# A change to a kernel

A Trainium2 kernel in Tile. Each change is traced through the code before it is run; then its result is given, and at the end why.

## The inputs

From the reference program:

~~~python
D_MODEL = 2048
BATCH = 1
SEQ = 256
DEPTH = 1
HEAD_DIM = 128
MIX_WIDTH = D_MODEL
A_HEADS = MIX_WIDTH // (2 * HEAD_DIM)
B_HEADS = MIX_WIDTH // (2 * HEAD_DIM)
A_WIDTH = A_HEADS * HEAD_DIM
B_WIDTH = B_HEADS * HEAD_DIM
DIFF_DIM = HEAD_DIM // 2
IN_WIDTH = 3 * A_WIDTH + 3 * B_WIDTH
DILATED_CONFIGS = ((128, 1), (512, 4), (2048, 16))
ROPE_THETA = 500000.0
ROPE_FRACTION = 4
D_FF = ((-(-8 * D_MODEL // 3) + 255) // 256) * 256
Q_BLOCK = 128
RMS_EPS = 1e-6
SUBLN_EPS = 1e-5
NEG_INF = -1e30
FOX_HEADS = 8
FOX_HD = 128
FOX_WIDTH = FOX_HEADS * FOX_HD
MLSTM_HEADS = 4
MLSTM_DQK = 128
MLSTM_DV = 256
MLSTM_QK_WIDTH = MLSTM_HEADS * MLSTM_DQK
MLSTM_V_WIDTH = MLSTM_HEADS * MLSTM_DV
MLSTM_CHUNK = 64
D_FF_2 = 5632
CONV_W = 3
EPS = 1e-6
OFF_FQ = 0
OFF_FK = OFF_FQ + FOX_WIDTH
OFF_FV = OFF_FK + FOX_WIDTH
OFF_FF = OFF_FV + FOX_WIDTH
OFF_MQ = OFF_FF + FOX_HEADS
OFF_MK = OFF_MQ + MLSTM_QK_WIDTH
OFF_MV = OFF_MK + MLSTM_QK_WIDTH
OFF_MO = OFF_MV + MLSTM_V_WIDTH
def setup_inputs(seed=0):
    out = dict(first_inputs(seed))
    for name, value in second_inputs(seed + 1).items():
        if name != "x":
            out[name + "_2"] = value
    return out
def setup_inputs(seed=0):
    import zlib
    import numpy as np
    out = dict(_drawn_inputs(seed))
    spreads = {}
    factors = {'lambda_qk': 8.0,
     'subln': 3.917,
     'norm_ffn': 3.302,
     'q_norm_g_2': 4.08,
     'k_norm_g_2': 3.201,
     'm_i_bias_2': 64.0,
     'conv_b_2': 4.135}
    for name, (base, spread) in spreads.items():
        noise = np.random.default_rng([zlib.crc32(name.encode()), seed]).standard_normal(out[name].shape)
        drawn = base * np.exp(spread * noise) if base else spread * noise
        out[name] = __import__('jax').numpy.asarray(drawn.astype(out[name].dtype))
    for name, factor in factors.items():
        out[name] = (out[name] * factor).astype(out[name].dtype)
    return out
~~~

## The kernel

This version passes the check below.

~~~python
import math
from contextlib import ExitStack
import numpy as np
import concourse.bass as bass
import concourse.tile as tile
from concourse import mybir
from concourse._compat import with_exitstack
F32 = mybir.dt.float32
F32R = mybir.dt.float32r
AF = mybir.ActivationFunctionType
ALU = mybir.AluOpType
AX = mybir.AxisListType
PSUM = bass.MemoryType.PSUM
P = 128
S = 256
D = 2048
KC = D // P
FF = 5632
FC = FF // P
HD = 128
EPS = 1e-6
SUBLN_EPS = 1e-5
LAM_INIT = 0.8 - 0.6 * math.exp(-0.3 * 0)
NEG = -1e30
WARM = 8
PARTS = ((0, 4), (4, 8), (8, 11))
N_SUM = 0
N_SUMD = 0
TT_BUFS = 1
N_SUMW = 0
G_ATTN, G_FFN, G_FINAL, G_N1, G_N2 = 0, 16, 32, 48, 64
G_MN, G_SUB, G_Q, G_K = 80, 88, 89, 90
G_CW = 91
G_CB = G_CW + 3 * 2 * FC
G_LQ = G_CB + 2 * FC
G_BIAS = G_LQ + 256
G_TOT = G_BIAS + 16
C_ID = 0
C_TRI = 128
C_CM = 384
C_CMT = 640
C_TOT = 896
R_MASK = 0
R_CA, R_SA, R_CB, R_SB = 512, 768, 1024, 1280
R_TOT = 1536
@with_exitstack
def body(ctx: ExitStack, tc: tile.TileContext, xT, xn, gfr, gp, cst, rst, w1, wo1, wgu, wd,
         wgate, wmo, wmv, wmq, wmk, wfox, wgs, wpr, wo2, wup, wd2, out):
    nc = tc.nc
    pe, act, dve, pool = nc.tensor, nc.scalar, nc.vector, nc.gpsimd
    cp = ctx.enter_context(tc.tile_pool(name="cp", bufs=1))
    xp = ctx.enter_context(tc.tile_pool(name="xp", bufs=8))
    rp = ctx.enter_context(tc.tile_pool(name="rp", bufs=3))
    sp = ctx.enter_context(tc.tile_pool(name="sp", bufs=4))
    np_ = ctx.enter_context(tc.tile_pool(name="np", bufs=1))
    psp = ctx.enter_context(tc.tile_pool(name="psp", bufs=8, space=PSUM))
    def raw_tile(src):
        t = rp.tile([P, 2048], F32, tag="raw", name="raw")
        n = src.shape[-1]
        nc.sync.dma_start(t[:, :n], src)
        return t
    def wtiles():
        wh = sp.tile([P, 1024], F32R, tag="wh", name="wh")
        wl = sp.tile([P, 1024], F32R, tag="wl", name="wl")
        return wh, wl
    def split(src, n):
        wh, wl = wtiles()
        act.copy(wh[:, :n], src)
        dve.tensor_sub(wl[:, :n], src, wh[:, :n].bitcast(F32))
        return wh, wl
    def bank(name="d"):
        t = psp.tile([P, 512], F32, tag="d", name=name)
        return t
    class Pair:
        def __init__(self, tag, pool_=xp):
            self.t = pool_.tile([P, 2, 2, S], F32R, tag=tag, name=tag)
            self.s = None
        def hi(self, j):
            return self.t[:, 0, j, :]
        def lo(self, j):
            return self.t[:, 1, j, :]
        def a(self, p, j, t):
            return self.t[:, p, j, t * P:(t + 1) * P]
        def put(self, j, src, scale=None):
            h, l = self.hi(j), self.lo(j)
            if scale is None:
                act.copy(h, src)
                dve.tensor_sub(l, src, h.bitcast(F32))
            else:
                act.activation(h, src, AF.Copy, scale=scale)
                dve.scalar_tensor_tensor(l, src, scale, h.bitcast(F32), op0=ALU.mult, op1=ALU.subtract)
        def put2(self, src):
            h, l = self.t[:, 0], self.t[:, 1]
            act.copy(h, src)
            dve.tensor_sub(l, src, h.bitcast(F32))
        def sums(self, stag, v):
            f = sx.tile([P, 4, P], F32, tag="sf", name="sf", bufs=2)
            a11, a12, a21, a22 = v[:, 0, 0:P], v[:, 1, 0:P], v[:, 0, P:S], v[:, 1, P:S]
            pool.tensor_sub(f[:, 0], a21, a22)
            pool.tensor_sub(f[:, 2], a11, a21)
            pool.tensor_sub(f[:, 1], f[:, 0], a11)
            pool.tensor_add(f[:, 3], a12, f[:, 1])
            s = sx.tile([P, 2, 4, P], F32R, tag=stag, name=stag)
            act.copy(s[:, 0], f)
            dve.tensor_sub(s[:, 1], f, s[:, 0].bitcast(F32))
            self.s = s
    def mm3(ps, ah, al, wh, wl, start, stop):
        pe.matmul(ps, ah, wh, start=start, stop=False)
        pe.matmul(ps, ah, wl, start=False, stop=False)
        pe.matmul(ps, al, wh, start=False, stop=stop)
    def mm_w(ps, wh, wl, pr, j, start, stop):
        pe.matmul(ps, wh, pr.t[:, :, j, :], start=start, stop=False)
        pe.matmul(ps[:, 0:S], wl, pr.hi(j), start=False, stop=stop)
    def wstat(ps, src, xs, first=True, last=True):
        raw = raw_tile(src)
        n = 2 * len(xs)
        h = (n + 1) // 2
        for a, b in ((0, h), (h, n)):
            wh, wl = split(raw[:, a * P:b * P], (b - a) * P)
            for k in range(a, b):
                o = (k - a) * P
                mm_w(ps, wh[:, o:o + P], wl[:, o:o + P], xs[k // 2], k % 2,
                     first and k == 0, last and k == n - 1)
    def xstat(src4, xr, pre=(), then=None):
        pp = (bank(), bank())
        for q in range(4):
            raw = pre[q] if q < len(pre) else raw_tile(src4[q])
            if then and q in then:
                then[q]()
            for h, kn in ((0, 1), (1, 1), (2, 2)) if pre and q == 0 else ((0, 2), (2, 2)):
                wh, wl = split(raw[:, h * 512:(h + kn) * 512], kn * 512)
                for kk in range(kn):
                    k = q * 4 + h + kk
                    a, b = wh[:, kk * 512:(kk + 1) * 512], wl[:, kk * 512:(kk + 1) * 512]
                    pr, j = xr[k // 2], k % 2
                    for t in range(2):
                        mm3(pp[t], pr.a(0, j, t), pr.a(1, j, t), a, b, k == 0, k == KC - 1)
        return pp
    def gemm(srcs, xs, n_sum):
        nk = len(xs)
        c = [[bank(), bank()], [bank(), bank()]]
        n_plain = nk - n_sum
        for i in range(n_plain):
            raw = raw_tile(srcs[i])
            for j in range(2):
                wh, wl = split(raw[:, j * 1024:(j + 1) * 1024], 1024)
                for t in range(2):
                    for n in range(2):
                        o = n * 512
                        mm3(c[t][n], xs[i].a(0, j, t), xs[i].a(1, j, t), wh[:, o:o + 512], wl[:, o:o + 512],
                            i == 0 and j == 0,
                            i == n_plain - 1 and j == 1 and (n_sum == 0 or (t == 1 and n == 1)))
        if n_sum == 0:
            return c, None
        p1, p5, p6, p7 = bank(), bank(), bank(), bank()
        p2, p3, p4 = c[0][0], c[0][1], c[1][0]
        for i in range(n_plain, nk):
            st, sp_ = i == n_plain, i == nk - 1
            raw = raw_tile(srcs[i])
            b11, b12, b21, b22 = (raw[:, o:o + 512] for o in (0, 512, 1024, 1536))
            tt = sx.tile([P, 4, 512], F32, tag="tt", name="tt", bufs=TT_BUFS)
            b1122 = raw.rearrange("p (a b) -> p a b", b=512)[:, 0:4:3, :]
            dve.tensor_add(tt[:, 0:2], b1122, b12.unsqueeze(1).to_broadcast([P, 2, 512]))
            dve.tensor_add(tt[:, 2], tt[:, 0], b22)
            dve.tensor_add(tt[:, 3], tt[:, 2], b21)
            pr = xs[i]
            s = pr.s
            def S_(q):
                return s[:, 0, q], s[:, 1, q]
            def A_(j, t):
                return pr.a(0, j, t), pr.a(1, j, t)
            wh, wl = split(b11, 512)
            mm3(p1, *A_(0, 0), wh[:, 0:512], wl[:, 0:512], st, sp_)
            wh, wl = split(raw[:, 1024:2048], 1024)
            mm3(p2, *A_(1, 0), wh[:, 0:512], wl[:, 0:512], n_plain == 0 and st, sp_)
            mm3(p3, *S_(3), wh[:, 512:1024], wl[:, 512:1024], n_plain == 0 and st, sp_)
            wh, wl = split(tt[:, 0:2].rearrange("p a b -> p (a b)"), 1024)
            mm3(p5, *S_(0), wh[:, 0:512], wl[:, 0:512], st, sp_)
            mm3(p7, *S_(2), wh[:, 512:1024], wl[:, 512:1024], st, sp_)
            wh, wl = split(tt[:, 2:4].rearrange("p a b -> p (a b)"), 1024)
            mm3(p6, *S_(1), wh[:, 0:512], wl[:, 0:512], st, sp_)
            mm3(p4, *A_(1, 1), wh[:, 512:1024], wl[:, 512:1024], n_plain == 0 and st, sp_)
        return c, (p1, p5, p6, p7)
    ET_BUFS = 10
    def et(name):
        t = sx.tile([P, 512], F32, tag="et", name=name, bufs=ET_BUFS)
        return t
    def parts(c, p):
        p1, p5, p6, p7 = p
        s1, x22, u2, u3, u4 = et("s1"), et("x22"), et("u2"), et("u3"), et("u4")
        act.copy(x22, c[1][1])
        act.copy(s1, p1)
        dve.tensor_add(u2, p6, s1)
        dve.tensor_add(u3, p7, u2)
        dve.tensor_sub(u4, u2, p5)
        return s1, x22, u2, u3, u4
    def blocks(c, p):
        if p is None:
            return c
        s1, x22, u2, u3, u4 = parts(c, p)
        o = [[et("c11"), et("c12")], [et("c21"), et("c22")]]
        dve.tensor_add(o[0][0], c[0][0], s1)
        dve.tensor_sub(o[0][1], c[0][1], u4)
        dve.tensor_add(o[1][0], c[1][0], u3)
        dve.tensor_sub(x22, x22, u3)
        dve.tensor_add(o[1][1], p[1], x22)
        return o
    def add_blocks(c, p, g):
        def r(t, n):
            o = g * 1024 + n * 512
            return resid[:, t, o:o + 512]
        if p is None:
            for t in range(2):
                for n in range(2):
                    dve.tensor_add(r(t, n), c[t][n], r(t, n))
            return
        s1, x22, u2, u3, u4 = et("s1"), None, et("u2"), et("u3"), et("u4")
        dve.tensor_add(r(1, 1), c[1][1], r(1, 1))
        act.copy(s1, p[0])
        pool.tensor_add(r(0, 0), r(0, 0), s1)
        dve.tensor_add(u2, p[2], s1)
        dve.tensor_add(u3, p[3], u2)
        dve.tensor_sub(u4, u2, p[1])
        pool.tensor_sub(r(0, 1), r(0, 1), u4)
        pool.tensor_add(r(1, 0), r(1, 0), u3)
        pool.tensor_sub(r(1, 1), r(1, 1), u3)
        dve.tensor_add(r(0, 0), c[0][0], r(0, 0))
        dve.tensor_add(r(0, 1), c[0][1], r(0, 1))
        dve.tensor_add(r(1, 0), c[1][0], r(1, 0))
        dve.tensor_add(r(1, 1), p[1], r(1, 1))
    def turned(srcs, i):
        ps = bank("tp")
        for j in range(2):
            for t in range(2):
                o = j * S + t * P
                f = (2 * i + j) * P
                pe.transpose(ps[:, o:o + P], srcs[t][:, f:f + P], ident)
        return ps.rearrange("p (j s) -> p j s", j=2)
    def pair_of(srcs, i, tag, gains=None, stag=None, pool_=xp):
        ps = turned(srcs, i)
        pr = Pair(tag, pool_)
        if stag is None and gains is None:
            pr.put2(ps)
        elif stag is None:
            for j in range(2):
                pr.put(j, ps[:, j], gains[j])
        else:
            v = sx.tile([P, 2, S], F32, tag="sv", name="sv", bufs=2)
            for j in range(2):
                if gains is None:
                    act.copy(v, ps)
                    break
                act.activation(v[:, j], ps[:, j], AF.Copy, scale=gains[j])
            pr.put2(v)
            pr.sums(stag, v)
        return pr
    def resid_cols(b):
        return [resid[:, t, b * 512:(b + 1) * 512] for t in range(2)]
    def resid_pairs(g, off, n_sum):
        out_ = []
        for b in (2 * g, 2 * g + 1):
            for i in range(2):
                k = 4 * b + 2 * i
                out_.append(pair_of(resid_cols(b), i, "x", [off(k), off(k + 1)],
                                    "sx" if k // 2 >= 8 - n_sum else None))
        return out_
    cst_t = cp.tile([P, C_TOT], F32, name="cst_t")
    gp_t = cp.tile([P, G_TOT], F32, name="gp_t")
    xin = cp.tile([P, 16 + KC * S], F32, name="xin")
    gx = xin[:, 0:16]
    xf = xin[:, 16:].rearrange("p (k s) -> p k s", k=KC)
    resid = xin[:, 16:].rearrange("p (t d) -> p t d", t=2)
    ones = cp.tile([P, P], F32, name="ones")
    dve.memset(ones, 1.0)
    ident = cst_t[:, C_ID:C_ID + P]
    tri = cst_t[:, C_TRI:C_TRI + S]
    cmask = cst_t[:, C_CM:C_CM + S]
    cmaskT = cst_t[:, C_CMT:C_CMT + S]
    def gain(off, k=0):
        return gp_t[:, off + k:off + k + 1]
    def rtok_from(ps, name, eps):
        r = np_.tile([P, 2], F32, tag=name, name=name)
        dve.tensor_scalar(r, ps, 1.0 / D, eps, op0=ALU.mult, op1=ALU.add)
        act.activation(r, r, AF.Sqrt)
        dve.reciprocal(r, r)
        return r
    def sumsq(acc):
        ps = bank()
        for t in range(2):
            pe.matmul(ps[:, t:t + 1], acc[:, t * P:(t + 1) * P], ones[:, 0:1], start=True, stop=True)
        return ps
    def row_squares(name):
        ss = np_.tile([P, 2, 4], F32, tag=name, name=name)
        def add(g, gf=None):
            for b in (2 * g, 2 * g + 1):
                for t in range(2):
                    v, q = resid_cols(b)[t], et("sq")
                    if gf is not None:
                        dve.tensor_mul(q, v, gf[:, b])
                        v = q
                    act.activation(q, v, AF.Square, accum_out=ss[:, t, b:b + 1])
        def done():
            r = np_.tile([P, 2], F32, tag=name + "s", name=name + "s")
            dve.tensor_reduce(r, ss, axis=AX.X, op=ALU.add)
            return r
        return add, done
    def resid_of(t, g):
        return resid[:, t, g * 1024:(g + 1) * 1024]
    def bcast(r, name):
        dg = np_.tile([P, S], F32, tag="dg", name="dg")
        for t in range(2):
            dve.tensor_scalar_mul(dg[:, t * P:(t + 1) * P], ident, r[:, t:t + 1])
        ps = bank()
        pe.matmul(ps[:, :S], ones, dg, start=True, stop=True)
        b = np_.tile([P, S], F32, tag=name, name=name)
        act.copy(b, ps[:, :S])
        return b
    warm = cp.tile([P, 1], F32, name="warm")
    act.copy(warm, ones[:, 0:1])
    pw = bank()
    for i in range(WARM):
        pe.matmul(pw[:, 0:P], ones, ones, start=True, stop=True)
    xr = []
    first = []
    sx = None
    raw0 = rp.tile([P, 2048], F32, tag="raw", name="raw")
    for a, b in ((0, 1), (1, 2), (2, 4), (4, 8), (8, 12), (12, 16)):
        lo = 0 if a == 0 else 16 + a * S
        nc.sync.dma_start(xin[:, lo:16 + b * S], xT[:, lo:16 + b * S])
        if b <= 4:
            nc.sync.dma_start(raw0[:, a * 512:b * 512], w1[0][0][:, a * 512:b * 512])
        for k in range(a, b):
            if k % 2 == 0:
                xr.append(Pair("x"))
            xr[-1].put(k % 2, xf[:, k, :], gx[:, k:k + 1])
        if b == 4:
            first.append(raw0)
        elif a in (4, 8):
            first.append(raw_tile(w1[0][a // 4]))
    y1 = []
    def ypair(ys, h=None):
        if len(ys) == ypair.n // 2:
            ys.append(Pair("y"))
        ypair.n += 1
        return ys[-1]
    ypair.n = 0
    with tc.tile_pool(name="a1", bufs=1) as ap1:
        rst_t = ap1.tile([P, R_TOT], F32, name="rst_t")
        maskA = rst_t[:, R_MASK:R_MASK + 512]
        pq = xstat(w1[0], xr, first)
        sqx = ap1.tile([P, 4, S], F32, tag="on", name="sqx")
        pool.tensor_mul(sqx, xf[:, 0:4], xf[:, 0:4])
        for i in range(1, 4):
            sqi = ap1.tile([P, 2, 4, S], F32, tag="qk", name="sqi", bufs=3)[:, 0]
            pool.tensor_mul(sqi, xf[:, 4 * i:4 * i + 4], xf[:, 4 * i:4 * i + 4])
            pool.tensor_add(sqx, sqx, sqi)
        for n in (2, 1):
            pool.tensor_add(sqx[:, 0:n], sqx[:, 0:n], sqx[:, n:2 * n])
        def consts():
            for d, src in ((cst_t, cst), (rst_t, rst), (gp_t, gp), (resid, xn)):
                tc.keep_in_program_order(nc.sync.dma_start(d, src))
        rl = []
        def r1_hook():
            rl.append(rtok_from(sumsq(sqx[:, 0])[:, 0:2], "rtok", EPS))
        pk = xstat(w1[1], xr, (), {1: consts, 2: r1_hook})
        r1 = rl[0]
        lqp = ap1.tile([P, 2, 64], F32, name="lqp")
        lqs = ap1.tile([P, 2], F32, name="lqs")
        nlam = ap1.tile([P, 1], F32, name="nlam")
        g08 = ap1.tile([P, 1], F32, name="g08")
        for i in range(2):
            o = G_LQ + i * 128
            dve.tensor_mul(lqp[:, i], gp_t[:, o:o + 64], gp_t[:, o + 64:o + 128])
        dve.tensor_reduce(lqs, lqp, axis=AX.X, op=ALU.add)
        act.activation(lqs, lqs, AF.Exp)
        dve.tensor_sub(nlam, lqs[:, 1:2], lqs[:, 0:1])
        dve.tensor_scalar_add(nlam, nlam, -LAM_INIT)
        dve.tensor_scalar_mul(g08, gain(G_SUB), 1.0 - LAM_INIT)
        def rope_T(pp, name, hb, r2, co, so):
            nat = ap1.tile([P, 2, 4, HD], F32, tag="nat", name="nat")
            for t in range(2):
                act.activation(nat[:, t], pp[t], AF.Copy, scale=r1[:, t:t + 1])
            v = nat.rearrange("p t h (c e) -> p t (h c) e", c=hb // 4)
            t1 = ap1.tile([P, 2, hb, 2 * r2], F32, tag="ro1", name="ro1")
            t2 = ap1.tile([P, 2, hb, 2 * r2], F32, tag="ro2", name="ro2")
            co = rst_t[:, co:co + 256].rearrange("p (t h e) -> p t h e", t=2, h=hb)
            so = rst_t[:, so:so + 256].rearrange("p (t h e) -> p t h e", t=2, h=hb)
            dve.tensor_mul(t1, v[:, :, :, 0:2 * r2], co)
            dve.tensor_mul(t2[:, :, :, 0:r2], v[:, :, :, r2:2 * r2], so[:, :, :, 0:r2])
            dve.tensor_mul(t2[:, :, :, r2:2 * r2], v[:, :, :, 0:r2], so[:, :, :, r2:2 * r2])
            dve.tensor_add(v[:, :, :, 0:2 * r2], t1, t2)
            dT = ap1.tile([P, 2, 4, S], F32R, tag="qk", name=name, bufs=3)
            for j in range(2):
                ps = bank()
                for h in range(2):
                    for t in range(2):
                        o = h * S + t * P
                        pe.transpose(ps[:, o:o + P], nat[:, t, 2 * j + h, :], ident)
                act.copy(dT[:, 0, 2 * j:2 * j + 2, :], ps)
                dve.tensor_sub(dT[:, 1, 2 * j:2 * j + 2, :], ps, dT[:, 0, 2 * j:2 * j + 2, :].bitcast(F32))
            return dT
        def scores(ps, qT, kT, h, lo, hi):
            for qt in range(2):
                o = ps[:, qt * S:(qt + 1) * S]
                for i, (a, b) in enumerate(((0, 0), (0, 1), (1, 0))):
                    pe.matmul(o, qT[lo:hi, a, h, qt * P:(qt + 1) * P], kT[lo:hi, b, h, :],
                              start=i == 0, stop=i == 2)
        def transpose4(sm, ps):
            for kt in range(2):
                for qt in range(2):
                    o = kt * S + qt * P
                    pe.transpose(ps[:, o:o + P], sm[:, qt, kt * P:(kt + 1) * P], ident)
            pT = ap1.tile([P, 2, S], F32, tag="pT", name="pT", bufs=2)
            act.copy(pT, ps)
            return pT
        def attn_a(qT, kT, v, h):
            ps = bank()
            scores(ps, qT, kT, h, 0, P)
            sm = ap1.tile([P, 2, S], F32, tag="sm", name="sm", bufs=3)
            dve.scalar_tensor_tensor(sm, ps, HD ** -0.5, maskA, op0=ALU.mult, op1=ALU.add)
            nm = ap1.tile([P, 2], F32, tag="nm", name="nm", bufs=4)
            dve.tensor_reduce(nm, sm, axis=AX.X, op=ALU.max, negate=True)
            den = ap1.tile([P, 2], F32, tag="den", name="den", bufs=4)
            for qt in range(2):
                act.activation(sm[:, qt], sm[:, qt], AF.Exp, bias=nm[:, qt:qt + 1],
                               accum_out=den[:, qt:qt + 1])
            dve.reciprocal(den, den)
            for qt in range(2):
                dve.tensor_scalar_mul(sm[:, qt], sm[:, qt], den[:, qt:qt + 1])
            pT = transpose4(sm, ps)
            po = ps
            for kt in range(2):
                pe.matmul(po[:, :S], v[:, kt, h, :], pT[:, kt, :], start=kt == 0, stop=kt == 1)
            ypair(y1).put(h % 2, po[:, :S])
        def attn_b(qT, kT, v, h, on, ss):
            smc, dnc = [], []
            for c in range(2):
                ps = bank()
                lo = 64 * c
                scores(ps, qT, kT, h, lo, lo + 64)
                nm = ap1.tile([P, 2], F32, tag="nm", name="nm", bufs=4)
                dve.tensor_reduce(nm, ps.rearrange("p (t s) -> p t s", t=2), axis=AX.X, op=ALU.max)
                dve.tensor_scalar_mul(nm, nm, -(64 ** -0.5))
                sm = ap1.tile([P, 2, S], F32, tag="sm", name="sm", bufs=3)
                den = ap1.tile([P, 2], F32, tag="den", name="den", bufs=4)
                for qt in range(2):
                    act.activation(sm[:, qt], ps[:, qt * S:(qt + 1) * S], AF.Exp,
                                   bias=nm[:, qt:qt + 1], scale=64 ** -0.5,
                                   accum_out=den[:, qt:qt + 1])
                dve.reciprocal(den, den)
                smc.append(sm)
                dnc.append(den)
            dve.tensor_scalar_mul(dnc[1], dnc[1], nlam[:, 0:1])
            for qt in range(2):
                dve.tensor_scalar_mul(smc[0][:, qt], smc[0][:, qt], dnc[0][:, qt:qt + 1])
                dve.scalar_tensor_tensor(smc[0][:, qt], smc[1][:, qt], dnc[1][:, qt:qt + 1],
                                         smc[0][:, qt], op0=ALU.mult, op1=ALU.add)
            aT = transpose4(smc[0], ps)
            po = ps
            for qt in range(2):
                for kt in range(2):
                    pe.matmul(po[:, qt * P:(qt + 1) * P], aT[:, kt, qt * P:(qt + 1) * P], v[:, kt, h, :],
                              start=kt == 0, stop=kt == 1)
            pv = po[:, :S].rearrange("p (t e) -> p t e", t=2)
            dve.tensor_copy(on[:, :, h, :], pv)
            for qt in range(2):
                sq = np_.tile([P, S], F32, tag="sqh", name="sqh", bufs=2)
                act.activation(sq[:, :P], pv[:, qt], AF.Square, accum_out=ss[:, qt, h:h + 1])
        for grp in range(4):
            isb = grp < 2
            if isb:
                hb, r2, co, so = 8, 8, R_CB, R_SB
            else:
                hb, r2, co, so = 4, 16, R_CA, R_SA
            if grp > 0:
                pq = xstat(w1[grp * 3], xr)
            qT = rope_T(pq, "qT", hb, r2, co, so)
            if grp > 0:
                pk = xstat(w1[grp * 3 + 1], xr)
            kT = rope_T(pk, "kT", hb, r2, co, so)
            pv = xstat(w1[grp * 3 + 2], xr)
            v = ap1.tile([P, 2, 4, HD], F32, tag="v", name="v")
            for t in range(2):
                act.activation(v[:, t], pv[t], AF.Copy, scale=r1[:, t:t + 1])
            if not isb:
                for h in range(4):
                    attn_a(qT, kT, v, h)
            else:
                on = ap1.tile([P, 2, 4, HD], F32, tag="on", name="on")
                ss = ap1.tile([P, 2, 4], F32, tag="ss", name="ss")
                for h in range(4):
                    attn_b(qT, kT, v, h, on, ss)
                dve.tensor_scalar(ss, ss, 1.0 / HD, SUBLN_EPS, op0=ALU.mult, op1=ALU.add)
                act.activation(ss, ss, AF.Sqrt)
                dve.reciprocal(ss, ss)
                for h in range(4):
                    for t in range(2):
                        dve.tensor_scalar_mul(on[:, t, h, :], on[:, t, h, :], ss[:, t, h:h + 1])
                    ps = bank()
                    for t in range(2):
                        pe.transpose(ps[:, t * P:(t + 1) * P], on[:, t, h, :], ident)
                    ypair(y1).put(h % 2, ps[:, :S], g08[:, 0:1])
        for half in range(2):
            for g in range(2):
                c, p = gemm(wo1[half][g], y1[4 * half:4 * half + 4], 0)
                add_blocks(c, p, g)
    sctx = ExitStack()
    sx = sctx.enter_context(tc.tile_pool(name="sx", bufs=max(1, N_SUM)))
    xr = []
    sq_add, sq_done = row_squares("sqa")
    for g in range(2):
        sq_add(g)
        xr += resid_pairs(g, lambda k: gain(G_FFN, k), N_SUM)
    rt = rtok_from(sq_done(), "rtok", EPS)
    gg = cp.tile([P, 16], F32, name="gg")
    dve.tensor_mul(gg, gp_t[:, G_FINAL:G_FINAL + 16], gp_t[:, G_N1:G_N1 + 16])
    xn_ = []
    sq1_add, sq1_done = row_squares("sqa")
    sq2_add, sq2_done = row_squares("sqb")
    for part, (ga, gb) in enumerate(PARTS):
        hs = []
        n_pairs = 2 * (gb - ga)
        for gi in range(ga, gb):
            c, p = gemm(wgu[gi], xr, N_SUM)
            o = blocks(c, p)
            ht = []
            for t in range(2):
                gt = et("gt")
                act.activation(gt, o[t][0], AF.Silu, scale=rt[:, t:t + 1])
                h = et("h")
                dve.scalar_tensor_tensor(h, o[t][1], rt[:, t:t + 1], gt, op0=ALU.mult, op1=ALU.mult)
                ht.append(h)
            for i in range(2):
                hs.append(pair_of(ht, i, "y", None, "sy" if len(hs) >= n_pairs - N_SUMD else None))
        for g in range(2):
            c, p = gemm([wd[g][2 * ga + i] for i in range(n_pairs)], hs, N_SUMD)
            add_blocks(c, p, g)
            if part == len(PARTS) - 1:
                sq1_add(g)
                xn_ += resid_pairs(g, lambda k: gg[:, k:k + 1], 0)
    xr = xn_
    gf = sx.tile([P, 4, 512], F32, tag="tt", name="gf", bufs=TT_BUFS)
    nc.sync.dma_start(gf, gfr)
    for g in range(2):
        sq2_add(g, gf)
    r3 = rtok_from(sq1_done(), "r3", EPS)
    t2 = np_.tile([P, 2], F32, tag="t2", name="t2")
    dve.tensor_mul(t2, r3, r3)
    dve.tensor_mul(t2, sq2_done(), t2)
    rt = rtok_from(t2, "rtok", EPS)
    dve.tensor_mul(rt, rt, r3)
    rb = bcast(rt, "rb")
    for t in range(2):
        dve.scalar_tensor_tensor(resid[:, t], resid[:, t], r3[:, t:t + 1], gf.rearrange("p a b -> p (a b)"),
                                 op0=ALU.mult, op1=ALU.mult)
    sctx.close()
    y2 = [None] * 8
    def y2put(k, src, scale=None):
        if y2[k // 2] is None:
            y2[k // 2] = Pair("y")
        y2[k // 2].put(k % 2, src, scale)
    with tc.tile_pool(name="a2", bufs=1) as ap2:
        def n4(name):
            t = ap2.tile([P, 1028], F32, tag="n4", name=name, bufs=9)
            return t
        wgh, wgl = split(raw_tile(wgate)[:, 0:KC * 32], KC * 32)
        pg = bank()
        for k in range(KC):
            o = k * 32
            pe.matmul(pg[0:32], wgh[:, o:o + 32], xr[k // 2].t[:, :, k % 2, :], start=k == 0, stop=False)
            pe.matmul(pg[0:32, 0:S], wgl[:, o:o + 32], xr[k // 2].hi(k % 2), start=False, stop=k == KC - 1)
        zT = ap2.tile([32, S], F32, tag="ev", name="zT", bufs=2)
        act.copy(zT, pg[0:32, S:2 * S])
        dve.tensor_add(zT, pg[0:32, 0:S], zT)
        pz = bank()
        for t in range(2):
            pe.transpose(pz[:, t * 32:(t + 1) * 32], zT[:, t * P:(t + 1) * P], ident[0:32, 0:32])
        z = ap2.tile([P, 2, 16], F32, name="z")
        for t in range(2):
            dve.scalar_tensor_tensor(z[:, t], pz[:, t * 32:t * 32 + 16], rt[:, t:t + 1],
                                     gp_t[:, G_BIAS:G_BIAS + 16], op0=ALU.mult, op1=ALU.add)
        mn = ap2.tile([P, 2, 16], F32, name="mn")
        e = ap2.tile([P, 2, 16], F32, name="e")
        u1 = ap2.tile([P, 2, 16], F32, name="u1")
        ln = ap2.tile([P, 2, 16], F32, name="ln")
        lf = ap2.tile([P, 2, 64], F32, name="lf")
        dve.memset(lf, 0.0)
        dve.tensor_scalar_min(mn, z, 0.0)
        dve.scalar_tensor_tensor(e, mn, -2.0, z, op0=ALU.mult, op1=ALU.add)
        act.activation(e, e, AF.Exp, scale=-1.0)
        dve.tensor_scalar_add(u1, e, 1.0)
        act.activation(ln, u1, AF.Ln)
        dve.scalar_tensor_tensor(e, u1, -1.0, e, op0=ALU.add, op1=ALU.subtract)
        dve.reciprocal(u1, u1)
        dve.tensor_mul(e, e, u1)
        dve.tensor_sub(ln, ln, e)
        for i in range(2):
            dve.tensor_sub(lf[:, :, 32 * i:32 * i + 16], mn, ln)
        pf = bank()
        pe.matmul(pf[:, 0:32], tri[:, 0:P], lf[:, 0, 0:32], start=True, stop=True)
        pe.matmul(pf[:, 32:64], tri[:, P:S], lf[:, 0, 0:32], start=True, stop=False)
        pe.matmul(pf[:, 32:64], tri[:, 0:P], lf[:, 1, 0:32], start=False, stop=True)
        Fn = ap2.tile([P, 2, 32], F32, name="Fn")
        dve.tensor_copy(Fn, pf[:, 0:64].rearrange("p (t h) -> p t h", t=2))
        pf = bank()
        pe.matmul(pf[0:64, 0:S], lf[:, 0], tri, start=True, stop=False)
        pe.matmul(pf[0:64, P:S], lf[:, 1], tri[:, 0:P], start=False, stop=True)
        oh = ap2.tile([64, 16], F32R, name="oh")
        for i in range(2):
            dve.tensor_copy(oh[32 * i:32 * i + 32], ident[32 * i:32 * i + 32, 32 * i:32 * i + 16])
        def onehot(j):
            return oh[:, j:j + 1].to_broadcast([64, P])
        def neg_stack(name, src, rep):
            t = ap2.tile([64, 384], F32R, name=name)
            for i in rep:
                n = S if i else P
                d = t[:, i:i + n]
                act.activation(d, src[:, :n], AF.Copy, scale=-1.0)
                dve.scalar_tensor_tensor(d[32:64], src[32:64, :n], -1.0, d[32:64].bitcast(F32),
                                         op0=ALU.mult, op1=ALU.subtract)
            return t
        nF = neg_stack("nF", pf[0:64, 0:S], (0, P))
        an = ap2.tile([P, 2, 64], F32, name="an")
        dve.memset(an, 0.0)
        for i in range(2):
            dve.tensor_sub(an[:, :, 32 * i:32 * i + 4], z[:, :, 8:12], Fn[:, :, 12:16])
        pf = bank()
        for t in range(2):
            pe.transpose(pf[0:64, t * P:(t + 1) * P], an[:, t], ident)
        ga_ = ap2.tile([64, 384], F32, tag="pT", name="ga_", bufs=2)
        gb_ = ap2.tile([64, 384], F32, tag="pT", name="gb_", bufs=2)
        dve.memset(ga_[:, 0:P], 0.0)
        dve.memset(gb_[:, 0:P], 0.0)
        dve.tensor_scalar_max(ga_[:, P:384], pf[0:64, 0:S], 0.0)
        for sh in (1, 2, 4, 8, 16, 32, 64, 128):
            dve.tensor_max(gb_[:, P:384], ga_[:, P:384], ga_[:, P - sh:384 - sh])
            ga_, gb_ = gb_, ga_
        nG = neg_stack("nG", ga_[:, P:384], (P,))
        pf = bank()
        for t in range(2):
            pe.transpose(pf[:, t * 32:(t + 1) * 32], ga_[0:32, P + t * P:P + (t + 1) * P], ident[0:32, 0:32])
        enm = ap2.tile([P, 2, 4], F32, name="enm")
        dve.tensor_add(enm, pf[:, 0:64].rearrange("p (t h) -> p t h", t=2)[:, :, 0:4], Fn[:, :, 12:16])
        act.activation(enm, enm, AF.Exp, scale=-1.0)
        mo, va = [], []
        for j in range(2):
            pp = xstat(wmo[j], xr)
            m = n4("mo")[:, 0:1024].rearrange("p (t h e) -> p t h e", t=2, h=2)
            for t in range(2):
                act.activation(m[:, t], pp[t].rearrange("p (h e) -> p h e", h=2), AF.Sigmoid,
                               scale=rt[:, t:t + 1])
            mo.append(m)
        for j in range(2):
            pp = xstat(wmv[j], xr)
            m = n4("va").rearrange("p (t h e) -> p t h e", t=2, h=2)
            dve.memset(m[:, :, :, 256:257], 1.0)
            for t in range(2):
                act.activation(m[:, t, :, 0:256], pp[t].rearrange("p (h e) -> p h e", h=2), AF.Copy,
                               scale=rt[:, t:t + 1])
            va.append(m)
        mT = []
        for w in (wmq, wmk):
            m = n4("mT")[:, 0:1024].rearrange("p (h s) -> p h s", h=4)
            for j in range(4):
                ps = bank()
                wstat(ps, w[j], xr)
                t = ap2.tile([P, S], F32, tag="ev", name="ev", bufs=2)
                act.copy(t, ps[:, S:2 * S])
                dve.tensor_add(t, ps[:, 0:S], t)
                dve.tensor_mul(m[:, j], t, rb)
            mT.append(m)
        mqT, mkT = mT
        mss = ap2.tile([P, 2, 4], F32, name="mss")
        def mlstm(j):
            pgm = bank()
            pe.matmul(pgm[:, :S], onehot(j), nG[:, P:384], start=True, stop=True)
            w = ap2.tile([P, 384], F32, tag="sm", name="w", bufs=3)
            dve.tensor_add(w[:, 0:S], pgm[:, 0:S], cmaskT)
            dve.tensor_add(w[:, S:384], pgm[:, P:S], cmaskT[:, 0:P])
            act.activation(w[:, 0:S], w[:, 0:S], AF.Exp, bias=an[:, 0, j:j + 1])
            act.activation(w[:, S:384], w[:, S:384], AF.Exp, bias=an[:, 1, j:j + 1])
            ps = bank()
            pe.matmul(ps[:, 0:S], mkT[:, j, 0:P], mqT[:, j, :], start=True, stop=True)
            pe.matmul(ps[:, S:384], mkT[:, j, P:S], mqT[:, j, P:S], start=True, stop=True)
            dve.scalar_tensor_tensor(w, ps[:, 0:384], HD ** -0.5, w, op0=ALU.mult, op1=ALU.mult)
            for t in range(2):
                po = (pgm, ps)[t]
                if t == 0:
                    pe.matmul(po[:, :257], w[:, 0:P], va[j // 2][:, 0, j % 2], start=True, stop=True)
                else:
                    pe.matmul(po[:, :257], w[:, P:S], va[j // 2][:, 0, j % 2], start=True, stop=False)
                    pe.matmul(po[:, :257], w[:, S:384], va[j // 2][:, 1, j % 2], start=False, stop=True)
                rd = ap2.tile([P, 1], F32, tag="rd", name="rd", bufs=4)
                dve.tensor_scalar(rd, po[:, 256:257], -1.0, enm[:, t, j:j + 1],
                                  op0=ALU.mult, op1=ALU.max)
                dve.tensor_max(rd, po[:, 256:257], rd)
                dve.reciprocal(rd, rd)
                sq = np_.tile([P, S], F32, tag="sqh", name="sqh", bufs=2)
                act.activation(sq, po[:, :S], AF.Square, scale=rd[:, 0:1], accum_out=mss[:, t, j:j + 1])
                m = mo[j // 2][:, t, j % 2]
                dve.scalar_tensor_tensor(m, po[:, :S], rd[:, 0:1], m, op0=ALU.mult, op1=ALU.mult)
        for j in range(4):
            mlstm(j)
        dve.tensor_scalar(mss, mss, 1.0 / 256, EPS, op0=ALU.mult, op1=ALU.add)
        act.activation(mss, mss, AF.Sqrt)
        dve.reciprocal(mss, mss)
        for j in range(4):
            for t in range(2):
                m = mo[j // 2][:, t, j % 2]
                dve.tensor_scalar_mul(m, m, mss[:, t, j:j + 1])
            for hf in range(2):
                ps = bank()
                for t in range(2):
                    pe.transpose(ps[:, t * P:(t + 1) * P], mo[j // 2][:, t, j % 2, hf * P:(hf + 1) * P], ident)
                y2put(8 + j * 2 + hf, ps[:, :S], gain(G_MN, j * 2 + hf))
        gqs = ap2.tile([P, 1], F32, name="gqs")
        dve.tensor_scalar_mul(gqs, gain(G_Q), HD ** -0.5)
        def head_norm_T(pp, name, g):
            nat = n4("nat")[:, 0:1024].rearrange("p (t h e) -> p t h e", t=2, h=4)
            for t in range(2):
                act.activation(nat[:, t], pp[t], AF.Copy, scale=rt[:, t:t + 1])
            ss = ap2.tile([P, 2, 4], F32, tag="fss", name="fss", bufs=2)
            for t in range(2):
                for h in range(4):
                    sq = np_.tile([P, S], F32, tag="sqh", name="sqh", bufs=2)
                    act.activation(sq[:, :P], nat[:, t, h], AF.Square, accum_out=ss[:, t, h:h + 1])
            dve.tensor_scalar(ss, ss, 1.0 / HD, EPS, op0=ALU.mult, op1=ALU.add)
            act.activation(ss, ss, AF.Sqrt)
            dve.reciprocal(ss, ss)
            for t in range(2):
                for h in range(4):
                    dve.tensor_scalar_mul(nat[:, t, h], nat[:, t, h], ss[:, t, h:h + 1])
            dT = n4(name)[:, 0:1024].rearrange("p (h s) -> p h s", h=4)
            for j in range(2):
                ps = bank()
                for h in range(2):
                    for t in range(2):
                        o = h * S + t * P
                        pe.transpose(ps[:, o:o + P], nat[:, t, 2 * j + h], ident)
                act.activation(dT[:, 2 * j:2 * j + 2], ps, AF.Copy, scale=g)
            return dT
        def fox(qT, kT, v, grp, h):
            hh = grp * 4 + h
            ps = bank()
            pe.matmul(ps[:, 0:384], onehot(hh), nF, start=True, stop=False)
            pe.matmul(ps[:, 0:P], qT[:, h, 0:P], kT[:, h, 0:P], start=False, stop=False)
            pe.matmul(ps[:, P:384], qT[:, h, P:S], kT[:, h, :], start=False, stop=True)
            sm = ap2.tile([P, 384], F32, tag="sm", name="sm", bufs=3)
            dve.scalar_tensor_tensor(sm[:, 0:P], ps[:, 0:P], Fn[:, 0, hh:hh + 1], cmask[:, P:S],
                                     op0=ALU.add, op1=ALU.add)
            dve.scalar_tensor_tensor(sm[:, P:384], ps[:, P:384], Fn[:, 1, hh:hh + 1], cmask,
                                     op0=ALU.add, op1=ALU.add)
            nm = ap2.tile([P, 2], F32, tag="nm", name="nm", bufs=3)
            den = ap2.tile([P, 2], F32, tag="den", name="den", bufs=3)
            rng = ((0, P), (P, 384))
            for qt, (a, b) in enumerate(rng):
                dve.tensor_reduce(nm[:, qt:qt + 1], sm[:, a:b], axis=AX.X, op=ALU.max, negate=True)
                act.activation(sm[:, a:b], sm[:, a:b], AF.Exp, bias=nm[:, qt:qt + 1],
                               accum_out=den[:, qt:qt + 1])
            dve.reciprocal(den, den)
            for qt, (a, b) in enumerate(rng):
                dve.tensor_scalar_mul(sm[:, a:b], sm[:, a:b], den[:, qt:qt + 1])
            pt = ps
            for i in range(3):
                pe.transpose(pt[:, i * P:(i + 1) * P], sm[:, i * P:(i + 1) * P], ident)
            pT = ap2.tile([P, 384], F32, tag="pT", name="pT", bufs=2)
            act.copy(pT, pt[:, 0:384])
            po = ps
            pe.matmul(po[:, :S], v[:, 0, h], pT[:, 0:S], start=True, stop=False)
            pe.matmul(po[:, P:S], v[:, 1, h], pT[:, S:384], start=False, stop=True)
            y2put(hh, po[:, :S])
        for grp in range(2):
            qT = head_norm_T(xstat(wfox[grp * 3], xr), "qT", gqs[:, 0:1])
            kT = head_norm_T(xstat(wfox[grp * 3 + 1], xr), "kT", gain(G_K))
            pv = xstat(wfox[grp * 3 + 2], xr)
            v = n4("v")[:, 0:1024].rearrange("p (t h e) -> p t h e", t=2, h=4)
            for t in range(2):
                act.activation(v[:, t], pv[t], AF.Copy, scale=rt[:, t:t + 1])
            for h in range(4):
                fox(qT, kT, v, grp, h)
    sctx = ExitStack()
    sx = sctx.enter_context(tc.tile_pool(name="sy", bufs=max(1, N_SUM)))
    mr = []
    ET_BUFS = 6
    with tc.tile_pool(name="mg", bufs=8) as mp:
        for b in range(4):
            c, p = gemm(wgs[b], xr, 0)
            gs = [[None, None], [None, None]]
            for t in range(2):
                for n in range(2):
                    gs[t][n] = mp.tile([P, 512], F32, tag="gs", name="gs")
                    act.activation(gs[t][n], c[t][n], AF.Sigmoid, scale=rt[:, t:t + 1])
            ms = []
            pp = [[bank(), bank()], [bank(), bank()]]
            for i in (1, 0):
                for q in range(2):
                    raw = raw_tile(wpr[b][i][q])
                    for h in range(2):
                        wh, wl = split(raw[:, h * 1024:(h + 1) * 1024], 1024)
                        for kk in range(2):
                            k = 4 * q + 2 * h + kk
                            pr, o = y2[4 * i + k // 2], kk * 512
                            for t in range(2):
                                mm3(pp[t][i], pr.a(0, kk, t), pr.a(1, kk, t), wh[:, o:o + 512], wl[:, o:o + 512],
                                    k == 0, k == 7)
                for t in range(2):
                    dve.tensor_mul(gs[t][i], pp[t][i], gs[t][i])
            for t in range(2):
                m = et("m")
                pool.tensor_add(m, gs[t][0], gs[t][1])
                ms.append(m)
            for i in range(2):
                mr.append(pair_of(ms, i, "m", None, "sx" if len(mr) >= 8 - N_SUMW else None, mp))
        xr = []
        sq_add, sq_done = row_squares("sqa")
        for g in range(2):
            c, p = gemm(wo2[g], mr, N_SUMW)
            add_blocks(c, p, g)
            sq_add(g)
            xr += resid_pairs(g, lambda k: gain(G_N2, k), 0)
        rt = rtok_from(sq_done(), "rtok", EPS)
        rb = bcast(rt, "rb")
    sctx.close()
    sctx = ExitStack()
    sx = sctx.enter_context(tc.tile_pool(name="sz", bufs=max(1, N_SUMD)))
    ET_BUFS = 6
    with tc.tile_pool(name="f2", bufs=1) as fp:
        def conv(n):
            ps = bank()
            wstat(ps, wup[n], xr)
            t = fp.tile([P, S], F32, tag="ev", name="ev", bufs=3)
            act.copy(t, ps[:, S:2 * S])
            dve.tensor_add(t, ps[:, 0:S], t)
            u = fp.tile([P, S], F32, tag="u", name="u", bufs=2)
            dve.tensor_mul(u, t, rb)
            o = fp.tile([P, S], F32, tag="cv", name="cv", bufs=4)
            cw = G_CW + 3 * n
            act.activation(o, u, AF.Identity, scale=gain(cw, 2), bias=gain(G_CB, n))
            dve.scalar_tensor_tensor(o[:, 1:], u[:, :S - 1], gain(cw, 1), o[:, 1:],
                                     op0=ALU.mult, op1=ALU.add)
            dve.scalar_tensor_tensor(o[:, 2:], u[:, :S - 2], gain(cw, 0), o[:, 2:],
                                     op0=ALU.mult, op1=ALU.add)
            return o
        for part, (ga, gb) in enumerate(PARTS):
            hs = []
            n_pairs = 2 * (gb - ga)
            for i in range(n_pairs):
                pr = Pair("y")
                hv = fp.tile([P, 2, S], F32, tag="hv", name="hv", bufs=2)
                for j in range(2):
                    n = 4 * ga + 2 * i + j
                    g = conv(n)
                    act.activation(g, g, AF.Silu)
                    u = conv(FC + n)
                    dve.tensor_mul(hv[:, j], u, g)
                pr.put2(hv)
                if i >= n_pairs - N_SUMD:
                    pr.sums("sy", hv)
                hs.append(pr)
            for g in range(2):
                c, p = gemm([wd2[g][2 * ga + i] for i in range(n_pairs)], hs, N_SUMD)
                add_blocks(c, p, g)
                if part == len(PARTS) - 1:
                    for t in range(2):
                        nc.scalar.dma_start(out[:, t, g * 1024:(g + 1) * 1024], resid_of(t, g))
    sctx.close()
def _xt(w, c0, n):
    return w[:, c0:c0 + n].reshape(4, 4, P, n).transpose(0, 2, 1, 3).reshape(4, P, 4 * n)
def _wt(w):
    k, m = w.shape
    return np.ascontiguousarray(w.reshape(k // P, P, m // P, P).transpose(2, 1, 0, 3)).reshape(m // P, P, k)
def _pairs(w):
    k, m = w.shape
    a = w.reshape(k // 256, 2, P, m // 1024, 1024).transpose(3, 0, 2, 1, 4)
    return np.ascontiguousarray(a).reshape(m // 1024, k // 256, P, 2048)
def _dn(w):
    return np.ascontiguousarray(_pairs(w))
def _zip(a, b):
    k, m = a.shape
    return np.stack([a.reshape(k, m // 512, 512), b.reshape(k, m // 512, 512)], 2).reshape(k, 2 * m)
def _cols(v):
    return np.ascontiguousarray(v.reshape(-1, P).T)
def _rope(rot, rep):
    inv = (np.float64(500000.0) ** (-np.arange(0, rot, 2, dtype=np.float64) / rot)).astype(np.float32)
    ang = (np.arange(S, dtype=np.float32)[:, None] * inv[None, :]).astype(np.float64)
    c, s = np.cos(ang).astype(np.float32), np.sin(ang).astype(np.float32)
    cc, ss = np.concatenate([c, c], 1), np.concatenate([-s, s], 1)
    def lay(a):
        a = np.broadcast_to(a.reshape(2, P, 1, rot), (2, P, rep, rot)).transpose(1, 0, 2, 3)
        return a.reshape(P, 2 * rep * rot)
    return lay(cc), lay(ss)
def _consts():
    i = np.arange(P)
    idt = np.eye(P, dtype=np.float32)
    tri = (i[:, None] <= np.arange(S)[None, :]).astype(np.float32)
    low = np.where(i[None, :] <= i[:, None], 0.0, NEG).astype(np.float32)
    zero = np.zeros((P, P), np.float32)
    cst = np.concatenate([idt, tri, zero, low, low.T, zero], 1)
    t = np.arange(S)
    dist = t[:, None] - t[None, :]
    cnt = (np.abs(dist) <= 64).astype(int) + (dist % 4 == 0) + (dist % 16 == 0)
    mask = np.where(cnt > 0, np.log(np.maximum(cnt, 1)), NEG).astype(np.float32)
    mask = mask.reshape(2, P, S).transpose(1, 0, 2).reshape(P, 2 * S)
    rst = np.concatenate([mask, *_rope(32, 4), *_rope(16, 8)], 1)
    return np.ascontiguousarray(cst), np.ascontiguousarray(rst)
def kernel(**inputs):
    import concourse.bacc as _bacc
    from concourse.bass_utils import run_bass_kernel_spmd as _run
    a = {k: np.asarray(v) for k, v in inputs.items()}
    w = {k: v[0] for k, v in a.items() if v.ndim == 3 and k != "x"}
    arr = {}
    arr["xT"] = np.concatenate([
        _cols(a["norm_attn"][0]), a["x"][0].T.reshape(KC, P, S).transpose(1, 0, 2).reshape(P, KC * S)], 1)
    arr["xn"] = a["x"][0].reshape(2, P, D).transpose(1, 0, 2)
    arr["gfr"] = np.broadcast_to(a["norm_final"][None], (P, D)).reshape(P, 4, 512)
    bias = np.concatenate([a["fox_f_bias_2"][0], a["m_i_bias_2"][0], a["m_f_bias_2"][0]])
    cw = w["conv_w_2"].reshape(3, 2 * FC, P).transpose(2, 1, 0).reshape(P, 6 * FC)
    arr["gp"] = np.ascontiguousarray(np.concatenate([
        _cols(a["norm_attn"][0]), _cols(a["norm_ffn"][0]), _cols(a["norm_final"]),
        _cols(a["norm1_g_2"][0]), _cols(a["norm2_g_2"][0]), _cols(a["m_norm_g_2"][0].reshape(-1)),
        _cols(a["subln"][0]), _cols(a["q_norm_g_2"][0]), _cols(a["k_norm_g_2"][0]),
        cw, _cols(a["conv_b_2"][0]),
        np.broadcast_to(w["lambda_qk"].reshape(1, 256), (P, 256)),
        np.broadcast_to(bias[None], (P, 16))], 1))
    arr["cst"], arr["rst"] = _consts()
    w1 = []
    for base in (3072, 3584, 0, 512):
        w1 += [_xt(w["w_in"], base + j * 1024, 512) for j in range(3)]
    arr["w1"] = np.stack(w1)
    arr["wo1"] = np.stack([_pairs(w["w_out"][1024:]), _pairs(w["w_out"][:1024])])
    arr["wgu"] = _pairs(_zip(w["w_gate"], w["w_up"]))
    arr["wd"] = _pairs(w["w_down"])
    w2 = w["w_in_2"]
    gate = np.concatenate([w2[:, 3072:3080], w2[:, 6152:6160], np.zeros((D, 16), np.float32)], 1)
    arr["wgate"] = np.ascontiguousarray(gate.reshape(KC, P, 32).transpose(1, 0, 2)).reshape(P, KC * 32)
    arr["wmo"] = np.stack([_xt(w2, 5128 + j * 512, 512) for j in range(2)])
    arr["wmv"] = np.stack([_xt(w2, 4104 + j * 512, 512) for j in range(2)])
    arr["wmq"], arr["wmk"] = _wt(w2[:, 3080:3592]), _wt(w2[:, 3592:4104])
    arr["wfox"] = np.stack([_xt(w2, g * 512 + j * 1024, 512) for g in range(2) for j in range(3)])
    arr["wgs"] = _pairs(_zip(w2[:, 6160:8208], w2[:, 8208:]))
    arr["wpr"] = np.stack([np.stack([x[:, b * 512:(b + 1) * 512].reshape(2, 4, P, 512).transpose(0, 2, 1, 3).reshape(2, P, 2048)
                                     for x in (w["w_proj_a_2"], w["w_proj_m_2"])]) for b in range(4)])
    arr["wo2"], arr["wup"], arr["wd2"] = _pairs(w["w_out_2"]), _wt(w["w_up_2"]), _pairs(w["w_down_2"])
    nc = _bacc.Bacc("TRN2", target_bir_lowering=False, num_devices=1)
    feeds, args = {}, {}
    for name, v in arr.items():
        v = np.ascontiguousarray(v)
        feeds[f"in_{name}"] = v
        args[name] = nc.dram_tensor(f"in_{name}", v.shape, mybir.dt.from_np(v.dtype), kind="ExternalInput").ap()
    args["out"] = nc.dram_tensor("out_0", (P, 2, D), F32, kind="ExternalOutput").ap()
    with tile.TileContext(nc, schedule_with_timeline_sim=True) as tc:
        body(tc, **args)
    r = _run(nc, [feeds], core_ids=[0])
    o = np.asarray(r.results[0]["out_0"])
    return np.ascontiguousarray(o.transpose(1, 0, 2).reshape(1, S, D))
~~~

## The check

Each version is built for the chip and then run in the instruction-level simulator with its race detector on. The run must end, and the outputs must be finite and agree with the reference within bounds. A version can fail by a data race, a semaphore race, a deadlock, NaN or inf, wrong values, a read of memory that it has not written, or a refusal by the build. The simulator fills memory that was never written with NaN and refuses most reads of bytes that still belong to an earlier tile. Tile gives a tile its slot at its first write; tiles of one tag take their slots in the order in which the code first writes them, while other ready work may be reordered; a deadlock over slots is found when the kernel is built.

## Change 1, to the kernel above

~~~diff
--- before.py
+++ after.py
@@ -25,7 +25,7 @@
 WARM = 8
 PARTS = ((0, 4), (4, 8), (8, 11))
 N_SUM = 0
-N_SUMD = 0
+N_SUMD = 3
 TT_BUFS = 1
 N_SUMW = 0
 G_ATTN, G_FFN, G_FINAL, G_N1, G_N2 = 0, 16, 32, 48, 64
~~~

### Trace

1. The diff has one hunk: `N_SUMD = 0` becomes `N_SUMD = 3`. It alters the stag argument `"sy" if len(hs) >= n_pairs - N_SUMD` in the first FFN, `gemm(..., hs, N_SUMD)` in both FFNs, `if i >= n_pairs - N_SUMD: pr.sums("sy", hv)` in the second, and the pool `sz`, whose `bufs=max(1, N_SUMD)` becomes 3. Tags newly used are `sf`, `sv`, `sy`, plus `tt` inside `gemm`. PSUM tag `d` gains p1, p5, p6, p7. The first FFN's pool is `sx`, with `bufs=max(1, N_SUM)`; N_SUM stays 0, so its bufs is 1.

2. Space, per partition. cp: 3584+2880+16448+512+32+64 = 23520. xp: two tags of 8 x 4096 = 65536. rp 24576, sp 32768, np_ about 4.3 KiB. Together about 151 KB. In the first FFN, `sx` holds et 10 x 2048 = 20480, tt 8192, sf 4096, sv 4096, sy 4096 = 40960, about 192 KB in all. In the second, `sz` holds sf 4096, sy 3 x 4096, tt 8192, et 12288 = 36864, and fp 13312, about 201 KB. The Trainium skill's SBUF page gives about 208 KiB usable, that is 212992 bytes. Both fit.

3. Operand legality. `sums` runs `pool.tensor_sub(f[:, 0], a21, a22)` on `v`, which `pair_of` fills by `act.copy(v, ps)`, so GpSimd reads SBUF only. In the second FFN `v` is `hv`, also SBUF. The `gemm` additions on `tt` take SBUF inputs. In `add_blocks` the pool operations read `resid`, s1, u3, u4, all SBUF, and each dve operation has one PSUM operand. `pair_of` reads N_SUMD nowhere else. Nothing is refused here.

4. First FFN, part 0: ga=0, gb=4, n_pairs=8. Pairs 0 to 4 have no stag. Pairs 5, 6 and 7 meet `len(hs) >= 5`, and each calls `pr.sums("sy", v)`, which runs `s = sx.tile([P, 2, 4, P], F32R, tag=stag, name=stag)` with no bufs argument. The pool default of 1 applies, so there is one slot for `sy`. Call the tiles s5, s6, s7.

5. Who keeps s5 alive? All three pairs are built before `for g in range(2): c, p = gemm([...], hs, N_SUMD)`. Each gemm reads `s = pr.s` through `S_(3)`, `S_(0)`, `S_(2)`, `S_(1)`. So s5 has readers at g=0, i=5 and again at g=1, i=5. The slot is released only after the g=1 readers. The first write of s6, `act.copy(s[:, 0], f)`, must wait for that release.

6. Can the g=1 readers of s5 run before s6 exists? Follow g=0: n_plain=5; trips i=0..4 fill c[0][0], c[0][1], c[1][0], c[1][1], four of the eight `d` slots. At i=5, p1, p5, p6, p7 are first written, taking the other four. Their stop flag is `sp_ = i == nk - 1`, that is i=7; p2, p3, p4 alias c[0][0], c[0][1], c[1][0], and they too receive products at i=6 and 7. Seven banks thus need s6 and s7 (or matmuls queued behind them) before `add_blocks` can evacuate them.

7. Does an early bank open a way round? c[1][1] ends in the plain trips, since its stop is `t == 1 and n == 1` at i == n_plain - 1. `dve.tensor_add(r(1, 1), c[1][1], r(1, 1))` can then free that one slot. The g=1 gemm needs c[0][0], c[0][1], c[1][0] and c[1][1] in its first plain trip, and writes p3 = c[0][1] with `S_(3)` at i=5. One freed slot serves c[0][0] only; the next needs a bank from the seven still accumulating. So the g=1 reads of s5 cannot be reached.

8. The cycle: s6's first write waits for s5's release; s5's release waits for the g=1 matmuls; those wait for PSUM slots; those slots wait for g=0 at i=6, which reads s6. Reordering other ready work cannot break it, because each edge is a data dependency or a slot.

9. Remaining place, second FFN: `sz` has bufs 3, so three `sy` tiles coexist, and `sf` at bufs=2 is consumed inside each `sums`. No such cycle arises there.

10. Weighing: space and operands close by the sums in step 2 and the memories in step 3. The `sy` cycle in part 0 of the first FFN holds on every schedule and is met at the build, before any value could be computed. The forecast is a deadlock over slots.

Verdict before the run: it deadlocks (chance of passing: 3 in 100).

### Result

The version deadlocked.

~~~text
DeadlockException: Deadlock detected!
Tile sy_4626 (needed by I-4627, InstTensorCopy from kernel.py::104) is waiting for a slot of tag 'sy' (without tag= or offset=, a tile's tag is its name) of pool 'sx' (bufs=1); all of that tag's slots are held by sy_4324.
Tile wh_4934 (needed by I-4936, InstTensorCopy from kernel.py::68) is waiting for a slot of tag 'wh' (without tag= or offset=, a tile's tag is its name) of pool 'sp' (bufs=4); all of that tag's slots are held by wh_4881, wh_4891, wh_4901, wh_4924.
Tile raw_5077 (needed by I-5078, InstDMACopy from kernel.py::60) is waiting for a slot of tag 'raw' (without tag= or offset=, a tile's tag is its name) of pool 'rp' (bufs=3); all of that tag's slots are held by raw_4975, raw_5009, raw_5043.
If the tiles on a line above must be live at the same time, raise bufs= for their tag or give some of them another tag.
  line 951, in kernel: with tile.TileContext(nc, schedule_with_timeline_sim=True) as tc:
~~~

## Trying a fix

Steps 4 to 8 found this. Tag sy of pool sx has bufs=1; sy_4324 is the holder and sy_4626, needed by I-4627, the waiter. The waits for wh and raw follow from it. The pool must hold the N_SUMD tiles that both gemms read; its bufs line is the one place that sizes it.

~~~diff
--- before.py
+++ after.py
@@ -506,5 +506,5 @@
                 add_blocks(c, p, g)
     sctx = ExitStack()
-    sx = sctx.enter_context(tc.tile_pool(name="sx", bufs=max(1, N_SUM)))
+    sx = sctx.enter_context(tc.tile_pool(name="sx", bufs=max(1, N_SUM, N_SUMD)))
     xr = []
     sq_add, sq_done = row_squares("sqa")
~~~

Three sy slots let the sums of one part coexist until the g=1 gemm has read them; the next part reuses them afterwards. Two more slots add 8192 bytes, about 200,000 in all against about 208 KiB; every other tag there sets its own bufs. The eight PSUM banks suffice, since add_blocks frees one gemm before the next. The seven-product algebra expands to the right blocks; rounding in the extra sums is the remaining, small risk. Chance of passing: 89 in 100.

The patched version passed the check.

The run confirms that the patched version builds and agrees with the reference; it was not run on a chip. The patch cures the fault, undoes none of the change, and gives up only the 8192 bytes per partition that the forecast counted. "the one place that sizes it" is false: a `bufs` argument on the tile made in `sums` would size the tag too.

## Why change 1 failed

A tile without its own `bufs` takes its pool's count. That count must cover every tile of the tag that has to exist before the first one's last reader can run and must itself live until then. Pool `sx` was sized by `N_SUM`, the tiles by `N_SUMD`. Before the change `N_SUMD = 0` kept `stag` at None, so no `sy` tile was made.

On a chip. The build stops while the instructions are being ordered, so no program exists and nothing reaches a chip.

The trace in hindsight. The forecast was right. Steps 4 and 5 decided it.

Step 3 is wrong in saying "`pair_of` reads N_SUMD nowhere else": `pair_of` never reads that name; its caller forms the `stag` argument from it.

Steps 6 to 8 close the ring with "those wait for PSUM slots". The message lists no `d` tile. It shows the `wh` tag full, and by the id spacing the waiting tile is likely the third split of trip i=7 in g=0, so the `wh` order already stops every g=1 split. The PSUM edge is not confirmed by the run.

Step 6 also overcounts in "Seven banks thus need s6 and s7": p1, p2 and p4 take only `A_` products. By the same id count the first split of i=7 likely no longer holds a `wh` slot, so p1 had its last product. Then p1 and p2 could be evacuated besides c[1][1], and step 7's "One freed slot" would be three, still short of the four that the first trip of g=1 needs.

The space totals in step 2 recount correctly for the failing version. The patched version passed, which bears out step 9 for the second FFN.

To carry over. When a constant turns on a tile without its own `bufs`, read which constant sizes its pool, and count how many such tiles must live until the last loop that reads them all.
